# A change to a kernel

A Trainium2 kernel in Tile. Each change is traced through the code before it is run; then its result is given, and at the end why.

## The inputs

From the reference program:

~~~python
D_MODEL = 2048
BATCH = 1
SEQ = 256
DEPTH = 2
HEAD_DIM = 64
SGU_WIDTH = D_MODEL // 2
N_SGU_HEADS = SGU_WIDTH // HEAD_DIM
SGU_HEAD_DIM = SGU_WIDTH // N_SGU_HEADS
CHUNK = 128
ATTN_WIDTH = D_MODEL - SGU_WIDTH
N_Q_HEADS = ATTN_WIDTH // HEAD_DIM
N_KV_HEADS = 4
GROUP = N_Q_HEADS // N_KV_HEADS
WINDOW = 128
BLOCK = 128
NUM_BUCKETS = 32
MAX_DISTANCE = 128
IN_WIDTH = 2 * SGU_WIDTH + N_Q_HEADS * HEAD_DIM + 2 * N_KV_HEADS * HEAD_DIM
D_FF = -(-8 * D_MODEL // (3 * 256)) * 256
EPS = 1e-6
NEG_INF = -1e30
kernel_name = "hybrid_sgu_swa_sink_trunk"
_drawn_inputs = setup_inputs
def setup_inputs(seed: int = 0) -> dict:
    key = jax.random.key(seed)
    ks = jax.random.split(key, 20)
    f32 = jnp.float32
    nrm = lambda k, shape, sc: jax.random.normal(k, shape, f32) * sc
    gain = lambda k, shape: 1.0 + 0.02 * jax.random.normal(k, shape, f32)
    return {
        "x": jax.random.normal(ks[0], (BATCH, SEQ, D_MODEL), f32),
        "rel_bias": nrm(ks[1], (NUM_BUCKETS, N_Q_HEADS), 0.1),
        "norm1_g": gain(ks[2], (DEPTH, D_MODEL)),
        "w_in": nrm(ks[3], (DEPTH, D_MODEL, IN_WIDTH), D_MODEL ** -0.5),
        "sgu_norm_g": gain(ks[4], (DEPTH, N_SGU_HEADS, SGU_HEAD_DIM)),
        "sgu_w": nrm(ks[5], (DEPTH, N_SGU_HEADS, CHUNK, CHUNK), CHUNK ** -0.5),
        "sgu_b": gain(ks[6], (DEPTH, N_SGU_HEADS, CHUNK)),
        "q_norm_g": gain(ks[7], (DEPTH, HEAD_DIM)),
        "k_norm_g": gain(ks[8], (DEPTH, HEAD_DIM)),
        "sinks": nrm(ks[9], (DEPTH, N_Q_HEADS), 0.5),
        "out_norm_a": gain(ks[10], (DEPTH, SGU_WIDTH)),
        "out_norm_b": gain(ks[11], (DEPTH, ATTN_WIDTH)),
        "w_out": nrm(ks[12], (DEPTH, D_MODEL, D_MODEL), D_MODEL ** -0.5),
        "norm2_g": gain(ks[13], (DEPTH, D_MODEL)),
        "w_gate": nrm(ks[14], (DEPTH, D_MODEL, D_FF), D_MODEL ** -0.5),
        "w_up": nrm(ks[15], (DEPTH, D_MODEL, D_FF), D_MODEL ** -0.5),
        "w_down": nrm(ks[16], (DEPTH, D_FF, D_MODEL), D_FF ** -0.5),
    }
def setup_inputs(seed=0):
    import zlib
    import numpy as np
    out = dict(_drawn_inputs(seed))
    spreads = {}
    factors = {'sgu_norm_g': 7.437,
     'sgu_b': 4.959,
     'q_norm_g': 4.72,
     'k_norm_g': 4.646,
     'out_norm_a': 3.962,
     'out_norm_b': 3.755,
     'norm2_g': 3.852,
     'sinks': 5.55}
    for name, (base, spread) in spreads.items():
        noise = np.random.default_rng([zlib.crc32(name.encode()), seed]).standard_normal(out[name].shape)
        drawn = base * np.exp(spread * noise) if base else spread * noise
        out[name] = __import__('jax').numpy.asarray(drawn.astype(out[name].dtype))
    for name, factor in factors.items():
        out[name] = (out[name] * factor).astype(out[name].dtype)
    return out
~~~

## The kernel

This version passes the check below.

~~~python
import itertools
import math
from contextlib import ExitStack
import numpy as np
import concourse.bass as bass
import concourse.tile as tile
from concourse import mybir
from concourse.masks import make_identity
from concourse._compat import with_exitstack
F32 = mybir.dt.float32
F32R = mybir.dt.float32r
BF16 = mybir.dt.bfloat16
AF = mybir.ActivationFunctionType
ALU = mybir.AluOpType
AX = mybir.AxisListType
PSUM = bass.MemoryType.PSUM
DRAM = bass.MemoryType.DRAM
P = 128
D = 2048
SEQ = 256
NTOK = SEQ // P
L = 2
HD = 64
NH = 16
NKV = 4
GRP = NH // NKV
WIN = 128
NBUCKET = 32
MAXDIST = 128
SW = 1024
DFF = 5632
NB = 512
KT = D // P
EPS = 1e-6
NEG = -1e30
NI = 3584 // NB
NFF = DFF // NB
ND = D // NB
FF_GROUPS = ((0, 4), (4, 4), (8, 3))
RL = 512
WARM = 12
C_G1 = 0
C_G2 = C_G1 + KT
C_GA = C_G2 + KT
C_GB = C_GA + KT // 2
C_SB = C_GB + KT // 2
C_SK = C_SB + NH
C_QG = C_SK + NH
C_KG = C_QG + 1
C_L = C_KG + 1
@with_exitstack
def trunk(ctx, tc, x, xt, w_in, w_out, w_gate, w_up, w_down, sgu_w, sgu_g, consts,
          rel_bias, onehot, radd, out):
    nc = tc.nc
    cp = ctx.enter_context(tc.tile_pool(name="cp", bufs=1))
    wp = ctx.enter_context(tc.tile_pool(name="wp", bufs=1))
    tp = ctx.enter_context(tc.tile_pool(name="tp", bufs=8))
    zp = ctx.enter_context(tc.tile_pool(name="zp", bufs=7))
    ap = ctx.enter_context(tc.tile_pool(name="ap", bufs=2))
    sp = ctx.enter_context(tc.tile_pool(name="sp", bufs=4))
    dp = ctx.enter_context(tc.tile_pool(name="dp", bufs=1, space=DRAM))
    pa = ctx.enter_context(tc.tile_pool(name="pa", bufs=4, space=PSUM))
    pm = ctx.enter_context(tc.tile_pool(name="pm", bufs=4, space=PSUM))
    def f(t):
        return t.bitcast(F32)
    def raw_load(src, parts=1):
        raw = wp.tile([P, 4, NB], F32, tag="raw", name="raw", bufs=3)
        n = 4 // parts
        for i in range(parts):
            nc.sync.dma_start(raw[:, i * n : (i + 1) * n, :], src[:, i * n : (i + 1) * n, :])
        return raw
    def split2(raw, c):
        wh = wp.tile([P, 2, NB], F32R, tag="wh", name="wh", bufs=5)
        wl = wp.tile([P, 2, NB], F32R, tag="wl", name="wl", bufs=5)
        step = 2 if clock[0] > 1 else 1
        for j in range(0, 2, step):
            src = raw[:, 2 * c + j : 2 * c + j + step, :]
            nc.scalar.copy(wh[:, j : j + step, :], src)
            nc.vector.tensor_tensor(
                wl[:, j : j + step, :], src, f(wh[:, j : j + step, :]), ALU.subtract
            )
        return wh, wl
    clock = [0]
    serial = itertools.count()
    pending = []
    def later(delay, fn):
        pending.append((clock[0] + delay, next(serial), fn))
    def tick():
        clock[0] += 1
        due = sorted((e for e in pending if e[0] <= clock[0]), key=lambda e: e[:2])
        pending[:] = [e for e in pending if e[0] > clock[0]]
        for e in due:
            e[2]()
    def new_acc():
        return [pa.tile([P, NB], F32, tag="acc", name=f"acc{t}") for t in range(NTOK)]
    def product(srcs, pairs):
        acc = new_acc()
        n = len(srcs)
        for i, src in enumerate(srcs):
            raw = raw_load(src, 4 if clock[0] == 0 else 2 if clock[0] < 8 else 1)
            for c in range(2):
                wh, wl = split2(raw, c)
                act = pairs[2 * i + c]
                for j in range(2):
                    first = i == 0 and c == 0 and j == 0
                    last = i == n - 1 and c == 1 and j == 1
                    for t in range(NTOK):
                        ah = act[:, 0, j, t * P : (t + 1) * P]
                        al = act[:, 1, j, t * P : (t + 1) * P]
                        nc.tensor.matmul(acc[t], ah, wh[:, j, :], start=first, stop=False)
                        nc.tensor.matmul(acc[t], ah, wl[:, j, :], start=False, stop=False)
                        nc.tensor.matmul(acc[t], al, wh[:, j, :], start=False, stop=last)
                tick()
        return acc
    cst = cp.tile([P, L, C_L], F32, tag="cst", name="cst")
    nc.sync.dma_start(cst, consts)
    junk = cp.tile([P, NB], BF16, tag="junk", name="junk")
    nc.vector.memset(junk, 1.0)
    heat = pm.tile([P, NB], F32, tag="sm", name="heat")
    for i in range(WARM):
        nc.tensor.matmul(heat, junk[:, :P], junk, start=i == 0, stop=i == WARM - 1)
    mhalf = cp.tile([P, 16], F32, tag="mhalf", name="mhalf")
    nc.vector.memset(mhalf, -0.5)
    tab = cp.tile([P, 16], F32, tag="tab", name="tab")
    nc.scalar.copy(tab, mhalf)
    ident = cp.tile([P, P], F32, tag="ident", name="ident")
    make_identity(nc, ident)
    def small(shape, name):
        return sp.tile(shape, F32, tag=name, name=name)
    anchor = [None]
    def inv_rms(ss, n, width):
        ms = small([P, n], f"ms{n}")
        nc.vector.tensor_scalar(ms, ss, 1.0 / width, EPS, ALU.mult, ALU.add)
        r = small([P, n], f"ir{n}")
        anchor[0] = nc.gpsimd.tensor_tensor(r, ms, mhalf[:, :n], ALU.pow)
        return r
    def split_gain(ps, lay, col, tag):
        pair = tp.tile([P, 2, 2, SEQ], F32R, tag=tag, name=tag)
        for j in range(2):
            g = cst[:, lay, col + j : col + j + 1]
            nc.scalar.activation(pair[:, 0, j, :], ps[:, j, :], AF.Copy, scale=g)
            nc.vector.scalar_tensor_tensor(
                pair[:, 1, j, :], ps[:, j, :], g, f(pair[:, 0, j, :]), ALU.mult, ALU.subtract
            )
        return pair
    def transpose_pair(blocks):
        ps = pm.tile([P, 2, SEQ], F32, tag="sm", name="ps_t")
        for j in range(2):
            for t in range(NTOK):
                nc.tensor.transpose(
                    ps[:, j, t * P : (t + 1) * P], blocks[t][:, j * P : (j + 1) * P], ident
                )
        return ps
    def sum_sq(dst, src):
        nc.scalar.activation(junk[:, : src.free_size()], src, AF.Square, accum_out=dst)
    def finish_rms(ss, width):
        tot = small([P, 1], "tot")
        nc.vector.tensor_reduce(tot, ss, AX.X, ALU.add)
        return inv_rms(tot, 1, width)
    def head_inv(z, n):
        sq = zp.tile([P, NB], F32, tag="z", name="sq")
        nc.vector.tensor_tensor(sq[:, : n * HD], z, z, ALU.mult)
        ss = small([P, n], f"hs{n}")
        nc.vector.tensor_reduce(
            ss, sq[:, : n * HD].rearrange("p (h d) -> p h d", d=HD), AX.X, ALU.add
        )
        return inv_rms(ss, n, HD)
    def bc(a, n):
        return a.unsqueeze(2).to_broadcast([P, a.shape[1], n])
    xres = cp.tile([P, NTOK, D], F32, tag="xres", name="xres")
    rdram = dp.tile([NH, P, SEQ], F32, tag="rdram", name="rdram")
    pairs1 = []
    ss1 = [small([P, ND], "ss4") for t in range(NTOK)]
    def first_pair(p, pairs=pairs1):
        xr = zp.tile([P, 2, SEQ], F32, tag="z", name="xr")
        nc.sync.dma_start(xr, xt[:, 2 * p : 2 * p + 2, :])
        pairs.append(split_gain(xr, 0, C_G1 + 2 * p, "hT"))
    def load_x(t, h, ss=ss1):
        c = slice(h * D // 2, (h + 1) * D // 2)
        nc.sync.dma_start(xres[:, t, c], x[t * P : (t + 1) * P, c])
        for n in range(2 * h, 2 * h + 2):
            sum_sq(ss[t][:, n : n + 1], xres[:, t, n * NB : (n + 1) * NB])
    def rel_table():
        relb = cp.tile([NBUCKET, NH], F32, tag="relb", name="relb")
        nc.gpsimd.dma_start(relb, rel_bias)
        oneh = zp.tile([NBUCKET, RL], F32, tag="z", name="oneh")
        nc.gpsimd.dma_start(oneh, onehot)
        rad = zp.tile([NH, RL], F32, tag="z", name="rad")
        nc.gpsimd.dma_start(rad, radd)
        ps_r = pm.tile([NH, RL], F32, tag="sm", name="ps_r")
        nc.tensor.matmul(ps_r, relb, oneh, start=True, stop=True)
        rsb = zp.tile([NH, RL], F32, tag="z", name="rsb")
        nc.vector.tensor_tensor(rsb, ps_r, rad, ALU.add)
        rline = dp.tile([NH, RL], F32, tag="rline", name="rline")
        nc.sync.dma_start(rline, rsb)
        skew = bass.AP(
            tensor=rline.tensor, offset=rline.offset + P - 1, ap=[[RL, NH], [-1, P], [1, SEQ]]
        )
        nc.sync.dma_start(rdram, skew)
    for p in range(2):
        first_pair(p)
    for p in range(2, KT // 2):
        later(p - 1, lambda p=p: first_pair(p))
    for i in range(2 * NTOK):
        later(5 + 2 * i, lambda i=i: load_x(i // 2, i % 2))
    later(11, rel_table)
    for lay in range(L):
        layer = {}
        def in_block(nb, lay=lay, pairs=pairs1):
            return product([w_in[lay, nb, c] for c in range(4)], pairs)
        def begin(lay=lay, layer=layer, ss1=ss1):
            layer["rstd1"] = [finish_rms(ss1[t], D) for t in range(NTOK)]
            nsink = small([P, NH], "nsink")
            nc.vector.tensor_scalar(nsink, cst[:, lay, C_SK : C_SK + NH], -1.0, None, ALU.mult)
            layer["nsink"] = nsink
        zkv = []
        kT = ap.tile([P, NKV, SEQ], F32, tag="kT", name="kT", bufs=1)
        def kv_norm(acc, lay=lay, layer=layer, zkv=zkv, kT=kT):
            kd = []
            for t in range(NTOK):
                z = ap.tile([P, NB], F32, tag=f"kv{t}", name="zkv", bufs=1)
                nc.scalar.activation(z, acc[t], AF.Copy, scale=layer["rstd1"][t])
                zkv.append(z)
                inv = head_inv(z[:, : NKV * HD], NKV)
                k2 = zp.tile([P, NKV, 2, HD], F32, tag="z", name="k2")
                kin = z[:, : NKV * HD].rearrange("p (h d) -> p h d", d=HD)
                for r in range(2):
                    nc.vector.tensor_tensor(k2[:, :, r, :], kin, bc(inv, HD), ALU.mult)
                kd.append(k2.rearrange("p h r d -> p (h r d)"))
            def to_T(c):
                ps = transpose_pair([kd[t][:, 2 * c * P : (2 * c + 2) * P] for t in range(NTOK)])
                nc.vector.tensor_scalar(
                    kT[:, 2 * c : 2 * c + 2, :], ps, cst[:, lay, C_KG : C_KG + 1], None, ALU.mult
                )
            for c in range(2):
                later(5 + c, lambda c=c: to_T(c))
        qT = [
            ap.tile([P, 4, SEQ], F32, tag=f"qT{b}", name=f"qT{b}", bufs=1) for b in range(2)
        ]
        def q_norm(b, acc, lay=lay, layer=layer, qT=qT):
            qn = []
            for t in range(NTOK):
                z = zp.tile([P, NB], F32, tag="z", name="zq")
                nc.scalar.activation(z, acc[t], AF.Copy, scale=layer["rstd1"][t])
                inv = head_inv(z, 8)
                z3 = z.rearrange("p (h d) -> p h d", d=HD)
                nc.vector.tensor_tensor(z3, z3, bc(inv, HD), ALU.mult)
                qn.append(z)
            def to_T(c):
                ps = transpose_pair([qn[t][:, 2 * c * P : (2 * c + 2) * P] for t in range(NTOK)])
                nc.vector.tensor_scalar(
                    qT[b][:, 2 * c : 2 * c + 2, :], ps, cst[:, lay, C_QG : C_QG + 1], None,
                    ALU.mult,
                )
            for c in range(2):
                later(5 + c, lambda c=c: to_T(c))
        ssb = [small([P, NKV], "ss4") for t in range(NTOK)]
        ob = {}
        bias = {}
        pairs_b = [None] * NKV
        def load_bias(g, bias=bias):
            bt = ap.tile([P, GRP, SEQ], F32, tag="bias", name="bias", bufs=1)
            nc.gpsimd.dma_start(bt, rdram[g * GRP : (g + 1) * GRP].rearrange("h q k -> q h k"))
            bias[g] = bt
        def attend(g, t, par, zkv=zkv, kT=kT, qT=qT, ob=ob, bias=bias, layer=layer):
            nk = (t + 1) * P
            k0 = SEQ - nk
            nh = 2 * len(par)
            heads = [h for h in range(GRP) if h % 2 in par]
            step = heads[1] - heads[0]
            nkb = nk // P
            nsink = layer["nsink"]
            s = ap.tile([P, nh, nk], F32, tag="spt", name="s", bufs=5)
            for r in par:
                ps = pm.tile([P, 2, nk], F32, tag="sm", name="ps_s")
                for i in range(2):
                    h = g * GRP + 2 * i + r
                    nc.tensor.matmul(
                        ps[:, i, :],
                        qT[h // 8][HD * r : HD * r + HD, (h % 8) // 2, t * P : (t + 1) * P],
                        kT[HD * r : HD * r + HD, g, :nk],
                        start=True,
                        stop=True,
                    )
                nc.vector.scalar_tensor_tensor(
                    s[:, par.index(r) :: len(par), :], ps, 1.0 / math.sqrt(HD),
                    bias[g][:, r::2, k0:], ALU.mult, ALU.add,
                )
            m = small([P, nh], f"m{nh}")
            nc.vector.tensor_reduce(m, s, AX.X, ALU.max)
            hs = slice(g * GRP + heads[0], (g + 1) * GRP, step)
            nm = small([P, nh], f"nm{nh}")
            nc.vector.scalar_tensor_tensor(nm, m, -1.0, nsink[:, hs], ALU.mult, ALU.min)
            es = small([P, nh], f"es{nh}")
            nc.vector.tensor_tensor(es, nm, nsink[:, hs], ALU.subtract)
            den = small([P, nh], f"den{nh}")
            for i in range(nh):
                nc.scalar.activation(
                    s[:, i, :], s[:, i, :], AF.Exp, bias=nm[:, i : i + 1],
                    accum_out=den[:, i : i + 1],
                )
            nc.scalar.activation(es, es, AF.Exp)
            rden = small([P, nh], f"rden{nh}")
            nc.vector.tensor_tensor(rden, den, es, ALU.add)
            nc.vector.reciprocal(rden, rden)
            pt = ap.tile([P, nh * nkb, P], F32, tag="spt", name="pt", bufs=5)
            def turn():
                pst = pm.tile([P, nh * nkb, P], F32, tag="sm", name="ps_p")
                s4 = s.rearrange("p h (b k) -> p (h b) k", k=P)
                for i in range(nh * nkb):
                    nc.tensor.transpose(pst[:, i, :], s4[:, i, :], ident)
                nc.vector.tensor_copy(pt, pst)
            def weigh():
                pv = pm.tile([P, nh, HD], F32, tag="sm", name="ps_v")
                for i in range(nh):
                    for b in range(nkb):
                        nc.tensor.matmul(
                            pv[:, i, :],
                            pt[:, i * nkb + b, :],
                            zkv[b][:, (NKV + g) * HD : (NKV + g + 1) * HD],
                            start=b == 0,
                            stop=b == nkb - 1,
                        )
                if (g, t) not in ob:
                    ob[g, t] = ap.tile([P, GRP * HD], F32, tag=f"ob{t}", name="ob", bufs=1)
                o3 = ob[g, t].rearrange("p (h d) -> p h d", d=HD)
                nc.vector.tensor_tensor(o3[:, heads[0] :: step, :], pv, bc(rden, HD), ALU.mult)
            later(3, turn)
            later(5, weigh)
        def attend_end(g, lay=lay, ob=ob, ssb=ssb, pairs_b=pairs_b):
            for t in range(NTOK):
                sum_sq(ssb[t][:, g : g + 1], ob[g, t])
            ps = transpose_pair([ob[g, t] for t in range(NTOK)])
            pairs_b[g] = split_gain(ps, lay, C_GB + 2 * g, "aT")
        gate = {}
        def v_gate(b, acc, lay=lay, layer=layer, gate=gate):
            wm = ap.tile([P, 8, P], F32, tag="wm", name="wm", bufs=1)
            with tc.issue_after(layer["anchor"].ins):
                nc.gpsimd.dma_start(wm, sgu_w[lay, :, 8 * b : 8 * b + 8, :])
            nc.gpsimd.affine_select(
                out=wm, in_=wm, pattern=[[0, 8], [1, P]], compare_op=ALU.is_ge, fill=0.0,
                base=0, channel_multiplier=-1,
            )
            gb = zp.tile([P, NB], F32, tag="z", name="gb")
            nc.gpsimd.dma_start(gb, sgu_g[lay, b * NB : (b + 1) * NB].partition_broadcast(P))
            v = ap.tile([P, NTOK, NB], F32, tag="v", name="v", bufs=2)
            vh = v.rearrange("p c (h d) -> p h c d", d=HD)
            gate[b] = v
            def spatial(half):
                hs = slice(4 * half, 4 * half + 4)
                ps = pm.tile([P, 4, NTOK, HD], F32, tag="sm", name="ps_g")
                for h in range(4):
                    nc.tensor.matmul(
                        ps[:, h], wm[:, 4 * half + h, :], vh[:, 4 * half + h],
                        start=True, stop=True,
                    )
                sb = cst[:, lay, C_SB + 8 * b + 4 * half : C_SB + 8 * b + 4 * half + 4]
                for t in range(NTOK):
                    nc.vector.tensor_tensor(vh[:, hs, t], ps[:, :, t], bc(sb, HD), ALU.add)
            for t in range(NTOK):
                nc.scalar.activation(v[:, t], acc[t], AF.Gelu, scale=layer["rstd1"][t])
                inv = head_inv(v[:, t], 8)
                v3 = v[:, t].rearrange("p (h d) -> p h d", d=HD)
                nc.vector.tensor_tensor(v3, v3, bc(inv, HD), ALU.mult)
                nc.vector.tensor_tensor(v[:, t], v[:, t], gb, ALU.mult)
            for half in range(2):
                later(6 + half, lambda half=half: spatial(half))
        ssa = [small([P, 2], "ss2") for t in range(NTOK)]
        pairs_a = []
        def u_gated(b, acc, lay=lay, layer=layer, gate=gate, ssa=ssa, pairs_a=pairs_a):
            us = []
            for t in range(NTOK):
                u = zp.tile([P, NB], F32, tag="z", name="u")
                nc.scalar.activation(u, acc[t], AF.Gelu, scale=layer["rstd1"][t])
                nc.vector.tensor_tensor(u, u, gate[b][:, t], ALU.mult)
                sum_sq(ssa[t][:, b : b + 1], u)
                us.append(u)
            def to_T(c):
                ps = transpose_pair([us[t][:, 2 * c * P : (2 * c + 2) * P] for t in range(NTOK)])
                pairs_a.append(split_gain(ps, lay, C_GA + 4 * b + 2 * c, "aT"))
            for c in range(2):
                later(2 + c, lambda c=c: to_T(c))
        def norm_block(n, ss, pairs, lay, col):
            def to_T(c):
                lo = n * NB + 2 * c * P
                ps = transpose_pair([xres[:, t, lo : lo + 2 * P] for t in range(NTOK)])
                pairs.append(split_gain(ps, lay, col + 4 * n + 2 * c, "hT"))
            for c in range(2):
                later(2 + c, lambda c=c: to_T(c))
            for t in range(NTOK):
                sum_sq(ss[t][:, n : n + 1], xres[:, t, n * NB : (n + 1) * NB])
        acc_kv = in_block(6)
        if lay == 0:
            later(5, begin)
            later(5, lambda: kv_norm(acc_kv))
        else:
            begin()
            kv_norm(acc_kv)
        acc = in_block(4)
        load_bias(0)
        q_norm(0, acc)
        units = [(g, t, par) for g in range(NKV) for t, par in ((0, (0, 1)), (1, (0,)), (1, (1,)))]
        for i, (g, t, par) in enumerate(units):
            at = 6 + (9 * i) // 4
            later(at, lambda g=g, t=t, par=par: attend(g, t, par))
            if i % 3 == 2:
                if g + 1 < NKV:
                    later(at, lambda g=g: load_bias(g + 1))
                later(at + 7, lambda g=g: attend_end(g))
        layer["anchor"] = anchor[0]
        q_norm(1, in_block(5))
        for b in range(2):
            v_gate(b, in_block(2 + b))
        for b in range(2):
            u_gated(b, in_block(b))
        rstd_b = [finish_rms(ssb[t], SW) for t in range(NTOK)]
        rstd_a = [finish_rms(ssa[t], SW) for t in range(NTOK)]
        ss2 = [small([P, ND], "ss4") for t in range(NTOK)]
        pairs2 = []
        def add_part(n, pairs, chunks, rstd):
            acc = product([w_out[lay, n, c] for c in chunks], pairs)
            for t in range(NTOK):
                xs = xres[:, t, n * NB : (n + 1) * NB]
                nc.vector.scalar_tensor_tensor(xs, acc[t], rstd[t], xs, ALU.mult, ALU.add)
        for part, n in (("b", 0), ("b", 1), ("a", 0), ("a", 1), ("b", 2), ("a", 2), ("b", 3), ("a", 3)):
            if part == "b":
                add_part(n, pairs_b, (2, 3), rstd_b)
            else:
                add_part(n, pairs_a, (0, 1), rstd_a)
                norm_block(n, ss2, pairs2, lay, C_G2)
        rstd2 = [finish_rms(ss2[t], D) for t in range(NTOK)]
        ss1 = [small([P, ND], "ss4") for t in range(NTOK)]
        pairs1 = []
        for b0, cnt in FF_GROUPS:
            pairs_f = []
            def act_T(c, sg, pairs_f=pairs_f):
                ps = transpose_pair([sg[t][:, 2 * c * P : (2 * c + 2) * P] for t in range(NTOK)])
                pair = tp.tile([P, 2, 2, SEQ], F32R, tag="aT", name="aT")
                nc.scalar.copy(pair[:, 0], ps)
                nc.vector.tensor_tensor(pair[:, 1], ps, f(pair[:, 0]), ALU.subtract)
                pairs_f.append(pair)
            for b in range(b0, b0 + cnt):
                acc = product([w_gate[lay, b, c] for c in range(4)], pairs2)
                sg = []
                for t in range(NTOK):
                    s = zp.tile([P, NB], F32, tag="z", name="sg")
                    nc.scalar.activation(s, acc[t], AF.Silu, scale=rstd2[t])
                    sg.append(s)
                acc = product([w_up[lay, b, c] for c in range(4)], pairs2)
                for t in range(NTOK):
                    nc.vector.scalar_tensor_tensor(
                        sg[t], acc[t], rstd2[t], sg[t], ALU.mult, ALU.mult
                    )
                for c in range(2):
                    later(2 + c, lambda c=c, sg=sg, act_T=act_T: act_T(c, sg))
            final = b0 + cnt == NFF
            for n in range(ND):
                acc = product([w_down[lay, b, n] for b in range(b0, b0 + cnt)], pairs_f)
                for t in range(NTOK):
                    xs = xres[:, t, n * NB : (n + 1) * NB]
                    nc.vector.tensor_tensor(xs, acc[t], xs, ALU.add)
                    if final and lay == L - 1:
                        nc.sync.dma_start(out[t * P : (t + 1) * P, n * NB : (n + 1) * NB], xs)
                if final and lay < L - 1:
                    norm_block(n, ss1, pairs1, lay + 1, C_G1)
def _bucket(dist):
    n = np.maximum(dist, 0)
    exact = NBUCKET // 2
    nf = np.maximum(n, 1).astype(np.float32)
    large = exact + (
        np.log(nf / np.float32(exact)) / np.float32(math.log(MAXDIST / exact))
        * np.float32(NBUCKET - exact)
    ).astype(np.int32)
    return np.where(n < exact, n, np.minimum(large, NBUCKET - 1))
def _blocks(w):
    l, k, n = w.shape
    return np.ascontiguousarray(
        w.reshape(l, k // NB, 4, P, n // NB, NB).transpose(0, 4, 1, 3, 2, 5)
    )
def _cols(g):
    return g.reshape(-1, P).T
def kernel(**inputs):
    import concourse.bacc as bacc
    from concourse.bass_utils import run_bass_kernel_spmd
    a = {k: np.asarray(v) for k, v in inputs.items()}
    x = a["x"].reshape(SEQ, D)
    xt = x.T.reshape(KT, P, SEQ).transpose(1, 0, 2)
    consts = np.concatenate(
        [
            np.concatenate(
                [
                    _cols(a["norm1_g"][l]),
                    _cols(a["norm2_g"][l]),
                    _cols(a["out_norm_a"][l]),
                    _cols(a["out_norm_b"][l]),
                    a["sgu_b"][l].T,
                    np.broadcast_to(a["sinks"][l], (P, NH)),
                    np.concatenate([a["q_norm_g"][l]] * 2)[:, None],
                    np.concatenate([a["k_norm_g"][l]] * 2)[:, None],
                ],
                axis=1,
            )[:, None]
            for l in range(L)
        ],
        axis=1,
    )
    m = np.arange(RL)
    dist = 2 * P - 1 - m
    valid = (dist >= 0) & (dist < WIN)
    onehot = ((np.arange(NBUCKET)[:, None] == _bucket(dist)[None]) & valid[None]).astype(np.float32)
    radd = np.broadcast_to(np.where(valid, 0.0, NEG).astype(np.float32), (NH, RL))
    down = a["w_down"].reshape(L, NFF, 4, P, ND, NB).transpose(0, 1, 4, 3, 2, 5)
    arrays = {
        "x": x,
        "xt": xt,
        "w_in": _blocks(a["w_in"]),
        "w_out": _blocks(a["w_out"]),
        "w_gate": _blocks(a["w_gate"]),
        "w_up": _blocks(a["w_up"]),
        "w_down": down,
        "sgu_w": a["sgu_w"].transpose(0, 3, 1, 2),
        "sgu_g": a["sgu_norm_g"].reshape(L, SW),
        "consts": consts,
        "rel_bias": a["rel_bias"],
        "onehot": onehot,
        "radd": radd,
    }
    arrays = {f"in_{k}_dram": np.ascontiguousarray(v) for k, v in arrays.items()}
    nc = bacc.Bacc("TRN2", target_bir_lowering=False, num_devices=1)
    args = [
        nc.dram_tensor(k, v.shape, mybir.dt.from_np(v.dtype), kind="ExternalInput").ap()
        for k, v in arrays.items()
    ]
    args.append(nc.dram_tensor("out_0_dram", (SEQ, D), F32, kind="ExternalOutput").ap())
    with tile.TileContext(nc) as tc:
        trunk(tc, *args)
    r = run_bass_kernel_spmd(nc, [arrays], core_ids=[0])
    return r.results[0]["out_0_dram"].reshape(1, SEQ, D)
~~~

## The check

Each version is built for the chip and then run in the instruction-level simulator with its race detector on. The run must end, and the outputs must be finite and agree with the reference within bounds. A version can fail by a data race, a semaphore race, a deadlock, NaN or inf, wrong values, a read of memory that it has not written, or a refusal by the build. The simulator fills memory that was never written with NaN and refuses most reads of bytes that still belong to an earlier tile. Tile gives a tile its slot at its first write; tiles of one tag take their slots in the order in which the code first writes them, while other ready work may be reordered; a deadlock over slots is found when the kernel is built.

## Change 1, to the kernel above

~~~diff
--- before.py
+++ after.py
@@ -36,7 +36,12 @@
 NI = 3584 // NB
 NFF = DFF // NB
 ND = D // NB
-FF_GROUPS = ((0, 4), (4, 4), (8, 3))
+S_BLOCKS = (1, 3, 5, 7, 8, 9, 10)
+STD_ORDER = (
+    ("gu", 0), ("gu", 2), ("down", (0, 1)), ("gu", 4), ("down", (2, 3)), ("gu", 6),
+    ("down", (4, 5)), ("down", (6, 7)), ("down", (8, 9)), ("down", (10,)),
+)
+STD_SHARE = 1.42
 RL = 512
 WARM = 12
 C_G1 = 0
@@ -55,26 +60,27 @@
     cp = ctx.enter_context(tc.tile_pool(name="cp", bufs=1))
     wp = ctx.enter_context(tc.tile_pool(name="wp", bufs=1))
     tp = ctx.enter_context(tc.tile_pool(name="tp", bufs=8))
-    zp = ctx.enter_context(tc.tile_pool(name="zp", bufs=7))
+    zp = ctx.enter_context(tc.tile_pool(name="zp", bufs=8))
     ap = ctx.enter_context(tc.tile_pool(name="ap", bufs=2))
     sp = ctx.enter_context(tc.tile_pool(name="sp", bufs=4))
     dp = ctx.enter_context(tc.tile_pool(name="dp", bufs=1, space=DRAM))
     pa = ctx.enter_context(tc.tile_pool(name="pa", bufs=4, space=PSUM))
-    pm = ctx.enter_context(tc.tile_pool(name="pm", bufs=4, space=PSUM))
+    pd = ctx.enter_context(tc.tile_pool(name="pd", bufs=2, space=PSUM))
+    pm = ctx.enter_context(tc.tile_pool(name="pm", bufs=2, space=PSUM))
     def f(t):
         return t.bitcast(F32)
     def raw_load(src, parts=1):
-        raw = wp.tile([P, 4, NB], F32, tag="raw", name="raw", bufs=3)
-        n = 4 // parts
+        raw = wp.tile([P, 2, NB], F32, tag="raw", name="raw", bufs=6)
+        n = 2 // parts
         for i in range(parts):
             nc.sync.dma_start(raw[:, i * n : (i + 1) * n, :], src[:, i * n : (i + 1) * n, :])
         return raw
-    def split2(raw, c):
-        wh = wp.tile([P, 2, NB], F32R, tag="wh", name="wh", bufs=5)
-        wl = wp.tile([P, 2, NB], F32R, tag="wl", name="wl", bufs=5)
+    def split2(raw):
+        wh = wp.tile([P, 2, NB], F32R, tag="wh", name="wh", bufs=4)
+        wl = wp.tile([P, 2, NB], F32R, tag="wl", name="wl", bufs=4)
         step = 2 if clock[0] > 1 else 1
         for j in range(0, 2, step):
-            src = raw[:, 2 * c + j : 2 * c + j + step, :]
+            src = raw[:, j : j + step, :]
             nc.scalar.copy(wh[:, j : j + step, :], src)
             nc.vector.tensor_tensor(
                 wl[:, j : j + step, :], src, f(wh[:, j : j + step, :]), ALU.subtract
@@ -85,38 +91,45 @@
     pending = []
     def later(delay, fn):
         pending.append((clock[0] + delay, next(serial), fn))
-    def tick():
-        clock[0] += 1
+    def tick(w=1.0):
+        clock[0] += w
         due = sorted((e for e in pending if e[0] <= clock[0]), key=lambda e: e[:2])
         pending[:] = [e for e in pending if e[0] > clock[0]]
         for e in due:
             e[2]()
-    def new_acc():
-        return [pa.tile([P, NB], F32, tag="acc", name=f"acc{t}") for t in range(NTOK)]
+    def new_acc(pool=pa, tag="acc"):
+        return [pool.tile([P, NB], F32, tag=tag, name=f"{tag}{t}") for t in range(NTOK)]
+    turns = itertools.count()
+    def small_ps(shape, name):
+        pool, tag = ((pm, "sm"), (pd, "dacc"))[next(turns) % 2]
+        return pool.tile(shape, F32, tag=tag, name=name)
+    def mm3(acc, ah, al, wh, wl, first, last):
+        nc.tensor.matmul(acc, ah, wh, start=first, stop=False)
+        nc.tensor.matmul(acc, ah, wl, start=False, stop=False)
+        nc.tensor.matmul(acc, al, wh, start=False, stop=last)
+    def unit(src, acts, acc, first, last):
+        raw = raw_load(src, 2 if clock[0] < 4 else 1)
+        wh, wl = split2(raw)
+        for j in range(2):
+            act, aj = acts[j]
+            for t in range(NTOK):
+                ts = slice(t * P, (t + 1) * P)
+                mm3(
+                    acc[t], act[:, 0, aj, ts], act[:, 1, aj, ts], wh[:, j, :], wl[:, j, :],
+                    first and j == 0, last and j == 1,
+                )
+        tick()
     def product(srcs, pairs):
         acc = new_acc()
         n = len(srcs)
         for i, src in enumerate(srcs):
-            raw = raw_load(src, 4 if clock[0] == 0 else 2 if clock[0] < 8 else 1)
-            for c in range(2):
-                wh, wl = split2(raw, c)
-                act = pairs[2 * i + c]
-                for j in range(2):
-                    first = i == 0 and c == 0 and j == 0
-                    last = i == n - 1 and c == 1 and j == 1
-                    for t in range(NTOK):
-                        ah = act[:, 0, j, t * P : (t + 1) * P]
-                        al = act[:, 1, j, t * P : (t + 1) * P]
-                        nc.tensor.matmul(acc[t], ah, wh[:, j, :], start=first, stop=False)
-                        nc.tensor.matmul(acc[t], ah, wl[:, j, :], start=False, stop=False)
-                        nc.tensor.matmul(acc[t], al, wh[:, j, :], start=False, stop=last)
-                tick()
+            unit(src, [(pairs[i], 0), (pairs[i], 1)], acc, i == 0, i == n - 1)
         return acc
     cst = cp.tile([P, L, C_L], F32, tag="cst", name="cst")
     nc.sync.dma_start(cst, consts)
     junk = cp.tile([P, NB], BF16, tag="junk", name="junk")
     nc.vector.memset(junk, 1.0)
-    heat = pm.tile([P, NB], F32, tag="sm", name="heat")
+    heat = small_ps([P, NB], "heat")
     for i in range(WARM):
         nc.tensor.matmul(heat, junk[:, :P], junk, start=i == 0, stop=i == WARM - 1)
     mhalf = cp.tile([P, 16], F32, tag="mhalf", name="mhalf")
@@ -143,8 +156,8 @@
                 pair[:, 1, j, :], ps[:, j, :], g, f(pair[:, 0, j, :]), ALU.mult, ALU.subtract
             )
         return pair
-    def transpose_pair(blocks):
-        ps = pm.tile([P, 2, SEQ], F32, tag="sm", name="ps_t")
+    def transpose_pair(blocks, ps=None):
+        ps = small_ps([P, 2, SEQ], "ps_t") if ps is None else ps
         for j in range(2):
             for t in range(NTOK):
                 nc.tensor.transpose(
@@ -187,7 +200,7 @@
         nc.gpsimd.dma_start(oneh, onehot)
         rad = zp.tile([NH, RL], F32, tag="z", name="rad")
         nc.gpsimd.dma_start(rad, radd)
-        ps_r = pm.tile([NH, RL], F32, tag="sm", name="ps_r")
+        ps_r = small_ps([NH, RL], "ps_r")
         nc.tensor.matmul(ps_r, relb, oneh, start=True, stop=True)
         rsb = zp.tile([NH, RL], F32, tag="z", name="rsb")
         nc.vector.tensor_tensor(rsb, ps_r, rad, ALU.add)
@@ -207,18 +220,19 @@
     for lay in range(L):
         layer = {}
         def in_block(nb, lay=lay, pairs=pairs1):
-            return product([w_in[lay, nb, c] for c in range(4)], pairs)
+            return product([w_in[lay, nb, c] for c in range(KT // 2)], pairs)
         def begin(lay=lay, layer=layer, ss1=ss1):
             layer["rstd1"] = [finish_rms(ss1[t], D) for t in range(NTOK)]
             nsink = small([P, NH], "nsink")
             nc.vector.tensor_scalar(nsink, cst[:, lay, C_SK : C_SK + NH], -1.0, None, ALU.mult)
             layer["nsink"] = nsink
         zkv = []
-        kT = ap.tile([P, NKV, SEQ], F32, tag="kT", name="kT", bufs=1)
+        kT = ap.tile([P, NKV, SEQ], F32, tag="big", name="kT", bufs=8)
         def kv_norm(acc, lay=lay, layer=layer, zkv=zkv, kT=kT):
             kd = []
-            for t in range(NTOK):
-                z = ap.tile([P, NB], F32, tag=f"kv{t}", name="zkv", bufs=1)
+            zz = ap.tile([P, NTOK, NB], F32, tag="big", name="zkv", bufs=8)
+            for t in range(NTOK):
+                z = zz[:, t]
                 nc.scalar.activation(z, acc[t], AF.Copy, scale=layer["rstd1"][t])
                 zkv.append(z)
                 inv = head_inv(z[:, : NKV * HD], NKV)
@@ -235,7 +249,7 @@
             for c in range(2):
                 later(5 + c, lambda c=c: to_T(c))
         qT = [
-            ap.tile([P, 4, SEQ], F32, tag=f"qT{b}", name=f"qT{b}", bufs=1) for b in range(2)
+            ap.tile([P, 4, SEQ], F32, tag="big", name=f"qT{b}", bufs=8) for b in range(2)
         ]
         def q_norm(b, acc, lay=lay, layer=layer, qT=qT):
             qn = []
@@ -259,7 +273,7 @@
         bias = {}
         pairs_b = [None] * NKV
         def load_bias(g, bias=bias):
-            bt = ap.tile([P, GRP, SEQ], F32, tag="bias", name="bias", bufs=1)
+            bt = ap.tile([P, GRP, SEQ], F32, tag="big", name="bias", bufs=8)
             nc.gpsimd.dma_start(bt, rdram[g * GRP : (g + 1) * GRP].rearrange("h q k -> q h k"))
             bias[g] = bt
         def attend(g, t, par, zkv=zkv, kT=kT, qT=qT, ob=ob, bias=bias, layer=layer):
@@ -270,9 +284,9 @@
             step = heads[1] - heads[0]
             nkb = nk // P
             nsink = layer["nsink"]
-            s = ap.tile([P, nh, nk], F32, tag="spt", name="s", bufs=5)
+            s = ap.tile([P, nh, nk], F32, tag="spt", name="s", bufs=4)
             for r in par:
-                ps = pm.tile([P, 2, nk], F32, tag="sm", name="ps_s")
+                ps = small_ps([P, 2, nk], "ps_s")
                 for i in range(2):
                     h = g * GRP + 2 * i + r
                     nc.tensor.matmul(
@@ -303,15 +317,15 @@
             rden = small([P, nh], f"rden{nh}")
             nc.vector.tensor_tensor(rden, den, es, ALU.add)
             nc.vector.reciprocal(rden, rden)
-            pt = ap.tile([P, nh * nkb, P], F32, tag="spt", name="pt", bufs=5)
+            pt = ap.tile([P, nh * nkb, P], F32, tag="spt", name="pt", bufs=4)
             def turn():
-                pst = pm.tile([P, nh * nkb, P], F32, tag="sm", name="ps_p")
+                pst = small_ps([P, nh * nkb, P], "ps_p")
                 s4 = s.rearrange("p h (b k) -> p (h b) k", k=P)
                 for i in range(nh * nkb):
                     nc.tensor.transpose(pst[:, i, :], s4[:, i, :], ident)
                 nc.vector.tensor_copy(pt, pst)
             def weigh():
-                pv = pm.tile([P, nh, HD], F32, tag="sm", name="ps_v")
+                pv = small_ps([P, nh, HD], "ps_v")
                 for i in range(nh):
                     for b in range(nkb):
                         nc.tensor.matmul(
@@ -334,7 +348,7 @@
             pairs_b[g] = split_gain(ps, lay, C_GB + 2 * g, "aT")
         gate = {}
         def v_gate(b, acc, lay=lay, layer=layer, gate=gate):
-            wm = ap.tile([P, 8, P], F32, tag="wm", name="wm", bufs=1)
+            wm = ap.tile([P, 8, P], F32, tag="big", name="wm", bufs=8)
             with tc.issue_after(layer["anchor"].ins):
                 nc.gpsimd.dma_start(wm, sgu_w[lay, :, 8 * b : 8 * b + 8, :])
             nc.gpsimd.affine_select(
@@ -343,12 +357,12 @@
             )
             gb = zp.tile([P, NB], F32, tag="z", name="gb")
             nc.gpsimd.dma_start(gb, sgu_g[lay, b * NB : (b + 1) * NB].partition_broadcast(P))
-            v = ap.tile([P, NTOK, NB], F32, tag="v", name="v", bufs=2)
+            v = ap.tile([P, NTOK, NB], F32, tag="big", name="v", bufs=8)
             vh = v.rearrange("p c (h d) -> p h c d", d=HD)
             gate[b] = v
             def spatial(half):
                 hs = slice(4 * half, 4 * half + 4)
-                ps = pm.tile([P, 4, NTOK, HD], F32, tag="sm", name="ps_g")
+                ps = small_ps([P, 4, NTOK, HD], "ps_g")
                 for h in range(4):
                     nc.tensor.matmul(
                         ps[:, h], wm[:, 4 * half + h, :], vh[:, 4 * half + h],
@@ -380,11 +394,39 @@
                 pairs_a.append(split_gain(ps, lay, C_GA + 4 * b + 2 * c, "aT"))
             for c in range(2):
                 later(2 + c, lambda c=c: to_T(c))
-        def norm_block(n, ss, pairs, lay, col):
+        def combine(ps, lay, col, ext):
+            g = zp.tile([P, 2, SEQ], F32, tag="z", name="g")
+            for j in range(2):
+                nc.scalar.activation(
+                    g[:, j, :], ps[:, j, :], AF.Copy, scale=cst[:, lay, col + j : col + j + 1]
+                )
+            pair = tp.tile([P, 2, 2, SEQ], F32R, tag="hT", name="hT")
+            nc.scalar.copy(pair[:, 0], g)
+            nc.vector.tensor_tensor(pair[:, 1], g, f(pair[:, 0]), ALU.subtract)
+            q = g.rearrange("p j (t c) -> p (j t) c", t=NTOK)
+            e = zp.tile([P, 4, P], F32, tag="z", name="e")
+            nc.vector.tensor_tensor(
+                e[:, 0:2, :], q[:, 0::3, :], q[:, 1:2, :].to_broadcast([P, 2, P]), ALU.subtract
+            )
+            nc.vector.scalar_tensor_tensor(
+                e[:, 2, :], e[:, 0, :], -1.0, q[:, 3, :], ALU.mult, ALU.subtract
+            )
+            nc.vector.scalar_tensor_tensor(
+                e[:, 3, :], e[:, 2, :], -1.0, q[:, 2, :], ALU.mult, ALU.subtract
+            )
+            x = ap.tile([P, 2, 4, P], F32R, tag="big", name="ext", bufs=8)
+            nc.scalar.copy(x[:, 0], e)
+            nc.vector.tensor_tensor(x[:, 1], e, f(x[:, 0]), ALU.subtract)
+            ext.append(x)
+            return pair
+        def norm_block(n, ss, pairs, lay, col, ext=None):
             def to_T(c):
                 lo = n * NB + 2 * c * P
                 ps = transpose_pair([xres[:, t, lo : lo + 2 * P] for t in range(NTOK)])
-                pairs.append(split_gain(ps, lay, col + 4 * n + 2 * c, "hT"))
+                at = col + 4 * n + 2 * c
+                pairs.append(
+                    split_gain(ps, lay, at, "hT") if ext is None else combine(ps, lay, at, ext)
+                )
             for c in range(2):
                 later(2 + c, lambda c=c: to_T(c))
             for t in range(NTOK):
@@ -417,6 +459,7 @@
         rstd_a = [finish_rms(ssa[t], SW) for t in range(NTOK)]
         ss2 = [small([P, ND], "ss4") for t in range(NTOK)]
         pairs2 = []
+        ext2 = []
         def add_part(n, pairs, chunks, rstd):
             acc = product([w_out[lay, n, c] for c in chunks], pairs)
             for t in range(NTOK):
@@ -424,38 +467,127 @@
                 nc.vector.scalar_tensor_tensor(xs, acc[t], rstd[t], xs, ALU.mult, ALU.add)
         for part, n in (("b", 0), ("b", 1), ("a", 0), ("a", 1), ("b", 2), ("a", 2), ("b", 3), ("a", 3)):
             if part == "b":
-                add_part(n, pairs_b, (2, 3), rstd_b)
+                add_part(n, pairs_b, range(4, 8), rstd_b)
             else:
-                add_part(n, pairs_a, (0, 1), rstd_a)
-                norm_block(n, ss2, pairs2, lay, C_G2)
+                add_part(n, pairs_a, range(4), rstd_a)
+                norm_block(n, ss2, pairs2, lay, C_G2, ext2)
         rstd2 = [finish_rms(ss2[t], D) for t in range(NTOK)]
+        nrstd2 = []
+        for t in range(NTOK):
+            nr = small([P, 1], "nr")
+            nc.vector.tensor_scalar(nr, rstd2[t], -1.0, None, ALU.mult)
+            nrstd2.append(nr)
         ss1 = [small([P, ND], "ss4") for t in range(NTOK)]
         pairs1 = []
-        for b0, cnt in FF_GROUPS:
-            pairs_f = []
-            def act_T(c, sg, pairs_f=pairs_f):
-                ps = transpose_pair([sg[t][:, 2 * c * P : (2 * c + 2) * P] for t in range(NTOK)])
-                pair = tp.tile([P, 2, 2, SEQ], F32R, tag="aT", name="aT")
-                nc.scalar.copy(pair[:, 0], ps)
-                nc.vector.tensor_tensor(pair[:, 1], ps, f(pair[:, 0]), ALU.subtract)
-                pairs_f.append(pair)
-            for b in range(b0, b0 + cnt):
-                acc = product([w_gate[lay, b, c] for c in range(4)], pairs2)
-                sg = []
-                for t in range(NTOK):
-                    s = zp.tile([P, NB], F32, tag="z", name="sg")
-                    nc.scalar.activation(s, acc[t], AF.Silu, scale=rstd2[t])
-                    sg.append(s)
-                acc = product([w_up[lay, b, c] for c in range(4)], pairs2)
-                for t in range(NTOK):
-                    nc.vector.scalar_tensor_tensor(
-                        sg[t], acc[t], rstd2[t], sg[t], ALU.mult, ALU.mult
-                    )
-                for c in range(2):
-                    later(2 + c, lambda c=c, sg=sg, act_T=act_T: act_T(c, sg))
-            final = b0 + cnt == NFF
+        pairs_f = {}
+        def act_T(b, c, sg, pairs_f=pairs_f):
+            ps = pm.tile([P, 2, SEQ], F32, tag="sm", name="ps_f")
+            transpose_pair([sg[t][:, 2 * c * P : (2 * c + 2) * P] for t in range(NTOK)], ps)
+            pair = tp.tile([P, 2, 2, SEQ], F32R, tag="aT", name="aT")
+            nc.scalar.copy(pair[:, 0], ps)
+            nc.vector.tensor_tensor(pair[:, 1], ps, f(pair[:, 0]), ALU.subtract)
+            pairs_f.setdefault(b, []).append(pair)
+        def act_later(b, sg, act_T=act_T):
+            for c in range(2):
+                later(2 + c, lambda c=c: act_T(b, c, sg))
+        def seven(b, lay=lay, pairs2=pairs2, ext2=ext2, act_later=act_later):
+            bank = [pa.tile([P, NB], F32, tag="acc", name=f"m{i}") for i in range(4)]
+            def s_unit(raw, m, i, op, first, last):
+                wh, wl = split2(raw)
+                for j in range(2):
+                    ah, al = (op(2 * i + j, h) for h in range(2))
+                    mm3(bank[m], ah, al, wh[:, j, :], wl[:, j, :], first and j == 0, last and j == 1)
+                tick(0.5)
+            def a_op(k, t):
+                return lambda p, h: pairs2[p][:, h, k, t * P : (t + 1) * P]
+            def e_op(n):
+                return lambda p, h: ext2[p][:, h, n, :]
+            kept = []
+            for i in range(4):
+                b12 = raw_load(w_up[lay, b, i, 0])
+                b11 = raw_load(w_gate[lay, b, i, 0])
+                b22 = raw_load(w_up[lay, b, i, 1])
+                t1 = wp.tile([P, 2, NB], F32, tag="raw", name="t1", bufs=6)
+                t2 = ap.tile([P, 2, NB], F32, tag="spt", name="t2", bufs=4)
+                first, last = i == 0, i == 3
+                s_unit(b11, 0, i, a_op(0, 0), first, last)
+                yield 0.5
+                nc.vector.tensor_tensor(t1, b11, b12, ALU.add)
+                nc.vector.tensor_tensor(t2, t1, b22, ALU.add)
+                nc.vector.tensor_tensor(b12, b12, b22, ALU.add)
+                s_unit(t1, 1, i, e_op(1), first, last)
+                yield 0.5
+                s_unit(t2, 3, i, e_op(2), first, last)
+                yield 0.5
+                s_unit(b12, 2, i, e_op(0), first, last)
+                yield 0.5
+                kept.append(t2)
+            m1 = zp.tile([P, NB], F32, tag="z", name="m1")
+            nc.scalar.copy(m1, bank[0])
+            u1 = zp.tile([P, NB], F32, tag="z", name="u1")
+            nc.vector.tensor_tensor(u1, bank[3], m1, ALU.add)
+            c22 = zp.tile([P, NB], F32, tag="z", name="c22")
+            nc.vector.tensor_tensor(c22, bank[2], u1, ALU.add)
+            nc.vector.tensor_tensor(c22, bank[1], c22, ALU.add)
+            yield "turn"
+            for i in range(4):
+                b21 = raw_load(w_gate[lay, b, i, 1])
+                b22 = raw_load(w_up[lay, b, i, 1])
+                last = i == 3
+                s_unit(b21, 0, i, a_op(1, 0), False, last)
+                yield 0.5
+                nc.vector.tensor_tensor(kept[i], kept[i], b21, ALU.add)
+                s_unit(kept[i], 2, i, a_op(1, 1), False, last)
+                yield 0.5
+                s_unit(b22, 1, i, e_op(3), False, last)
+                yield 0.5
+            sg = [zp.tile([P, NB], F32, tag="z", name="sg") for t in range(NTOK)]
+            nc.scalar.activation(sg[0], bank[0], AF.Silu, scale=rstd2[0])
+            nc.vector.tensor_tensor(sg[1], bank[2], u1, ALU.add)
+            nc.scalar.activation(sg[1], sg[1], AF.Silu, scale=rstd2[1])
+            nc.vector.tensor_tensor(u1, bank[1], u1, ALU.add)
+            for t, c in ((0, u1), (1, c22)):
+                nc.vector.scalar_tensor_tensor(sg[t], c, nrstd2[t], sg[t], ALU.mult, ALU.mult)
+            act_later(b, sg)
+            yield "turn"
+        seven_done = [False]
+        def s_stream(seven=seven):
+            for b in S_BLOCKS:
+                yield from seven(b)
+        def even(b, w, lay=lay, pairs2=pairs2):
+            acc = new_acc(pd, "dacc")
+            for i in range(4):
+                for q in range(2):
+                    acts = [(pairs2[2 * i + j], q) for j in range(2)]
+                    unit(w[lay, b, i, q], acts, acc, i == 0 and q == 0, i == 3 and q == 1)
+                    yield True
+            return acc
+        def gate_up(b, even=even, act_later=act_later):
+            acc = yield from even(b, w_gate)
+            sg = []
+            for t in range(NTOK):
+                s = zp.tile([P, NB], F32, tag="z", name="sg")
+                nc.scalar.activation(s, acc[t], AF.Silu, scale=rstd2[t])
+                sg.append(s)
+            acc = yield from even(b, w_up)
+            for t in range(NTOK):
+                nc.vector.scalar_tensor_tensor(
+                    sg[t], acc[t], rstd2[t], sg[t], ALU.mult, ALU.mult
+                )
+            act_later(b, sg)
+        def down(blocks, final, lay=lay, pairs_f=pairs_f, norm_block=norm_block, ss1=ss1, pairs1=pairs1):
             for n in range(ND):
-                acc = product([w_down[lay, b, n] for b in range(b0, b0 + cnt)], pairs_f)
+                while any(len(pairs_f.get(b, [])) < 2 for b in blocks):
+                    yield False
+                acc = new_acc() if seven_done[0] else new_acc(pd, "dacc")
+                for k, b in enumerate(blocks):
+                    for c in range(2):
+                        pair = pairs_f[b][c]
+                        unit(
+                            w_down[lay, b, n, c], [(pair, 0), (pair, 1)], acc,
+                            k == 0 and c == 0, k == len(blocks) - 1 and c == 1,
+                        )
+                        yield True
                 for t in range(NTOK):
                     xs = xres[:, t, n * NB : (n + 1) * NB]
                     nc.vector.tensor_tensor(xs, acc[t], xs, ALU.add)
@@ -463,6 +595,22 @@
                         nc.sync.dma_start(out[t * P : (t + 1) * P, n * NB : (n + 1) * NB], xs)
                 if final and lay < L - 1:
                     norm_block(n, ss1, pairs1, lay + 1, C_G1)
+        def std_stream(gate_up=gate_up, down=down):
+            for k, (kind, what) in enumerate(STD_ORDER):
+                if kind == "gu":
+                    yield from gate_up(what)
+                else:
+                    yield from down(what, k == len(STD_ORDER) - 1)
+        other = std_stream()
+        owed = 0.0
+        for said in s_stream():
+            owed = max(owed, 2.0) if said == "turn" else owed + said * STD_SHARE
+            while owed >= 1.0 and next(other, False):
+                owed -= 1.0
+        seven_done[0] = True
+        for went in other:
+            if not went:
+                tick()
 def _bucket(dist):
     n = np.maximum(dist, 0)
     exact = NBUCKET // 2
@@ -475,8 +623,11 @@
 def _blocks(w):
     l, k, n = w.shape
     return np.ascontiguousarray(
-        w.reshape(l, k // NB, 4, P, n // NB, NB).transpose(0, 4, 1, 3, 2, 5)
+        w.reshape(l, k // (2 * P), 2, P, n // NB, NB).transpose(0, 4, 1, 3, 2, 5)
     )
+def _parities(w):
+    l, k, n = w.shape
+    return w.reshape(l, k // (4 * P), 2, 2, P, n // NB, NB).transpose(0, 5, 1, 3, 4, 2, 6)
 def _cols(g):
     return g.reshape(-1, P).T
 def kernel(**inputs):
@@ -509,14 +660,14 @@
     valid = (dist >= 0) & (dist < WIN)
     onehot = ((np.arange(NBUCKET)[:, None] == _bucket(dist)[None]) & valid[None]).astype(np.float32)
     radd = np.broadcast_to(np.where(valid, 0.0, NEG).astype(np.float32), (NH, RL))
-    down = a["w_down"].reshape(L, NFF, 4, P, ND, NB).transpose(0, 1, 4, 3, 2, 5)
+    down = a["w_down"].reshape(L, NFF, 2, 2, P, ND, NB).transpose(0, 1, 5, 2, 4, 3, 6)
     arrays = {
         "x": x,
         "xt": xt,
         "w_in": _blocks(a["w_in"]),
         "w_out": _blocks(a["w_out"]),
-        "w_gate": _blocks(a["w_gate"]),
-        "w_up": _blocks(a["w_up"]),
+        "w_gate": _parities(a["w_gate"]),
+        "w_up": _parities(a["w_up"]),
         "w_down": down,
         "sgu_w": a["sgu_w"].transpose(0, 3, 1, 2),
         "sgu_g": a["sgu_norm_g"].reshape(L, SW),
~~~

### Trace

1. The diff in order:
   - Constants: `S_BLOCKS`, `STD_ORDER` and `STD_SHARE` replace `FF_GROUPS`.
   - Pools: `z` goes from 7 to 8. PSUM becomes `pa` 4, `pd` 2 (tag `dacc`) and `pm` 2 (tag `sm`). `raw` is now 6 x [P,2,NB]; `wh`/`wl` are 4 each.
   - `tick(w)`, `small_ps`, `mm3` and `unit` are new, and `product` is rewritten.
   - `kT`, `zkv`, `qT`, `bias`, `wm`, `v` and the new `ext` share tag `big`, 8 slots. `spt` has 4 slots.
   - `combine` and `norm_block(..., ext)` are new, as are `nrstd2`, `seven`, `even`, `gate_up`, `down` and the interleaving loop.
   - Host: `_blocks`, `_parities` and the `down` layout.

2. Host layouts. `_parities` splits k as 512i + 256a + 128q + p and gives `[l, nb, i, q, p, a, n]`, so `w_gate[lay,b,i,q]` slot `j` is k tile 2(2i+j)+q. `even` reads `pairs2[2 * i + j]` at parity `q`, the same tile. `_blocks` chunk c holds tiles 2c and 2c+1, matching `pairs[i]`. `w_out` chunks 4..7 start at row 1024, the attention half. `w_down` comes out as `[L,b,n,c,P,j,NB]`. All agree.

3. Does the seven-product algebra hold? In `combine`, q0=A11, q1=A21, q2=A12, q3=A22. Then e0=A11-A21, e1=A22-A21, e2=A21-A11-A22 and e3=A11+A22-A21-A12. With B11, B21 gate and B12, B22 up:
   - `u1` = A11B11 + e2(B11+B12+B22).
   - `c22` = bank2 + bank1 + u1 = -(A21B12+A22B22).
   - bank0 ends as A11B11+A12B21.
   - bank2 + u1 = A21B11+A22B21.
   - bank1 + u1 = -(A11B12+A12B22).

   The negative results meet `nrstd2`. Values are right.

4. Accumulation continues after `stop=True` and a mid-read. The Trainium skill's PSUM page says `last_mm` has no observable effect and that a synchronised partial read is allowed. Each of the four banks holds one group, so no `start` clears another's bits.

5. SBUF per partition in bytes: hT 32768, aT 32768, raw 24576, wh 16384, wl 16384, z 16384, big 32768, spt 16384; sum 188416. `ob` 2048 and `xres` 16384 give 206848. junk, ident, mhalf, tab, relb and cst add about 2400. Small tiles: 22 tags x 4 x 32 plus `nsink` 256 make 3072. The total is about 212320 against about 208 KiB (224 KiB less the 16 KiB carveout). It fits narrowly. PSUM is 4+2+2 = 8 banks.

6. Slots of `big`. At clock 40, after `load_bias(3)`, the live tiles are kT, zkv, qT1, bias, v0, wm1, v1: 7 of 8. The first `ext` is written near clock 70, after the last gate read at 56. Eight `ext` tiles then fill the tag exactly, until the sevens end. This closes.

7. Slots of `aT`. Per seven the standard stream gets 11+2+8+2 = 23 units. Blocks 1, 3, 5, 7, 8 arrive near units 23, 46, 69, 92, 115. The downs run at 32-48, 64-80, 96-112, 112-128. At 46 blocks 0..3 are live (8 tiles); at 96 blocks 4..7 (8). Block 8 arrives after 112. This closes.

8. `raw` and `spt`: the pinned `b12` holds one slot until its own split, while each standard load releases on its own split. The four `t2` tiles fill `spt` and free in order in the second phase. No cycle.

9. Now `pd`, two slots. `small_ps` alternates: `((pm, "sm"), (pd, "dacc"))[next(turns) % 2]`. `even` opens `new_acc(pd, "dacc")`, two tiles held through 8 units. Can a `small_ps` call fall inside that span? `act_T` takes `pm` explicitly, so it does not. `norm_block` calls `transpose_pair([...])` with no `ps`, so it does go through `small_ps`.

10. The timing is set by the last `norm_block(3, ss2, pairs2, ...)`, at clock T. It queues `to_T(0)` at T+2 and `to_T(1)` at T+3. No tick lies between this and the FFN loop. By hand:
    - First `s_unit`: clock T+0.5, `owed` 0.71, nothing.
    - Second `s_unit`: clock T+1, `owed` 1.42. `gate_up(0)` starts; `unit` writes dacc0 and dacc1 by its matmuls, then `tick()` moves to T+2 and fires `to_T(0)`. `owed` is 0.42.
    - Third `s_unit`: T+2.5, `owed` 1.13; another standard unit ticks to T+3.5 and fires `to_T(1)`.

    Both calls come after both accumulators' first writes.

11. Which pool do the two calls take? They are consecutive on `turns`, with no other `small_ps` user pending: attention and gating finished long before, and the earlier norm blocks fired during later `w_out` products. So exactly one lands on `dacc`, whatever the parity. It is the third tile of a two-slot tag.

12. Can dacc0 or dacc1 be released without it? They are released after the `AF.Silu` reads of `acc`, which follow `even(0, w_gate)` at i == 3. That trip reads `pairs2[6]` and `pairs2[7]`. These are written by `combine` from the two transposes, one of which sits in the waiting `dacc` tile. So the transpose waits for the accumulator slot, the accumulator's last matmuls wait for the pair, and the pair waits for the transpose.

13. Does reordering escape it? Tiles of one tag are first written in code order, so the accumulators take their slots before the transpose tile. Other ready work does not free either slot. The cycle is in the data itself.

14. Elsewhere, at layer end, `down((10,))` runs with `seven_done` set and takes `pa`, so its `norm_block` transposes find `dacc` free. The fault is at the `w_out` to FFN boundary, already in layer 0.

15. Weighing: the algebra, layouts and space close. The two-slot `dacc` cycle is independent of schedule and parity and would be found while slots are assigned at build. The forecast is a slot deadlock.

Verdict before the run: it deadlocks (chance of passing: 4 in 100).

### Result

The version deadlocked.

~~~text
DeadlockException: Deadlock detected!
Tile ps_t_2820 (needed by I-2821, InstMatmult from kernel.py::163) is waiting for a slot of tag 'dacc' of pool 'pd' (bufs=2); all of that tag's slots are held by dacc0_2754, dacc1_2755.
Tile wh_3103 (needed by I-3105, InstTensorCopy from kernel.py::84) is waiting for a slot of tag 'wh' (without tag= or offset=, a tile's tag is its name) of pool 'wp' (bufs=4); all of that tag's slots are held by wh_3004, wh_3042, wh_3066, wh_3084.
Tile raw_3212 (needed by I-3213, InstDMACopy from kernel.py::76) is waiting for a slot of tag 'raw' (without tag= or offset=, a tile's tag is its name) of pool 'wp' (bufs=6); all of that tag's slots are held by raw_3058, raw_3123, raw_3151, raw_3176, raw_3194, t1_3064.
If the tiles on a line above must be live at the same time, raise bufs= for their tag or give some of them another tag.
  line 686, in kernel: with tile.TileContext(nc) as tc:
~~~

## Trying a fix

Steps 9 to 12 found this: `ps_t_2820` is the `norm_block` transpose, and `dacc0_2754` and `dacc1_2755` are `even(0, w_gate)`'s accumulators. The `wh` and `raw` lines are queues stalled behind it. The transposes need a pool that no accumulator holds; `pm` serves, as in `act_T`.

~~~diff
--- before.py
+++ after.py
@@ -423,5 +423,6 @@
             def to_T(c):
                 lo = n * NB + 2 * c * P
-                ps = transpose_pair([xres[:, t, lo : lo + 2 * P] for t in range(NTOK)])
+                ps = pm.tile([P, 2, SEQ], F32, tag="sm", name="ps_n")
+                transpose_pair([xres[:, t, lo : lo + 2 * P] for t in range(NTOK)], ps)
                 at = col + 4 * n + 2 * c
                 pairs.append(
~~~

Every `norm_block` transpose now takes `sm`, whose two slots hold only short-lived tiles, so none waits for a `dacc` accumulator. No space is added. Recounted in code order, `aT` and `big` peak at exactly 8 of 8 and `spt` at 4 of 4, which closes. What remains is a fault that the deadlock hid: the banks resumed after `stop=True`, or the rounding of the seven-product form. Chance of passing: 83 in 100.

The patched version stopped with an error in the simulator.

~~~text
RuntimeError: I-3220: start=False matmul into m0_2719 outside an open accumulation group in that PSUM bank (none started, already stopped, or the data belongs to another group): missing start=True?
~~~

### A second try, on top of the first

The first fault is gone; a second that it hid now shows. The message says that a `start=False` matmul, I-3220, enters `m0_2719`, a bank of `seven`, with no group open. The first four trips end with `last = i == 3`, which gives `stop=True` and closes banks 0, 1 and 2; the second loop's `s_unit(..., False, last)` resumes them. Step 4 argued from the chip, where `last_mm` has no effect, but the check keeps group state. Banks 1 and 2 carry the same slip. Leaving the groups open would close it only if reads of an open group pass. Fresh groups need no such read: the second loop starts anew, and the first partial sums wait in SBUF: `m1`, `v1` = bank 2 + `u1`, and `u1` plus bank 1.

~~~diff
--- before.py
+++ after.py
@@ -529,6 +529,8 @@
             nc.vector.tensor_tensor(u1, bank[3], m1, ALU.add)
             c22 = zp.tile([P, NB], F32, tag="z", name="c22")
-            nc.vector.tensor_tensor(c22, bank[2], u1, ALU.add)
-            nc.vector.tensor_tensor(c22, bank[1], c22, ALU.add)
+            v1 = zp.tile([P, NB], F32, tag="z", name="v1")
+            nc.vector.tensor_tensor(v1, bank[2], u1, ALU.add)
+            nc.vector.tensor_tensor(c22, bank[1], v1, ALU.add)
+            nc.vector.tensor_tensor(u1, bank[1], u1, ALU.add)
             yield "turn"
             for i in range(4):
@@ -536,14 +538,15 @@
                 b22 = raw_load(w_up[lay, b, i, 1])
                 last = i == 3
-                s_unit(b21, 0, i, a_op(1, 0), False, last)
+                s_unit(b21, 0, i, a_op(1, 0), i == 0, last)
                 yield 0.5
                 nc.vector.tensor_tensor(kept[i], kept[i], b21, ALU.add)
-                s_unit(kept[i], 2, i, a_op(1, 1), False, last)
+                s_unit(kept[i], 2, i, a_op(1, 1), i == 0, last)
                 yield 0.5
-                s_unit(b22, 1, i, e_op(3), False, last)
+                s_unit(b22, 1, i, e_op(3), i == 0, last)
                 yield 0.5
-            sg = [zp.tile([P, NB], F32, tag="z", name="sg") for t in range(NTOK)]
-            nc.scalar.activation(sg[0], bank[0], AF.Silu, scale=rstd2[0])
-            nc.vector.tensor_tensor(sg[1], bank[2], u1, ALU.add)
+            sg = [m1, v1]
+            nc.vector.tensor_tensor(m1, bank[0], m1, ALU.add)
+            nc.scalar.activation(sg[0], m1, AF.Silu, scale=rstd2[0])
+            nc.vector.tensor_tensor(v1, bank[2], v1, ALU.add)
             nc.scalar.activation(sg[1], sg[1], AF.Silu, scale=rstd2[1])
             nc.vector.tensor_tensor(u1, bank[1], u1, ALU.add)
~~~

Every group in `seven` now opens with `start=True`, and each bank is read only after `stop=True`. Four `z` tiles (`m1`, `u1`, `v1`, `c22`) live through the second loop, and the standard stream's gate adds two: 6 of 8, because `m1` and `v1` double as `sg`. The sums equal those of step 3 apart from the rounding of a separate add. What remains is mainly the error bounds, or a later fault still unseen. Chance of passing: 86 in 100.

The patched version passed the check.

The run confirms that both faults are mended for the check; the patched version was not run on a chip. The first hunk alone removed the deadlock. The hunks in `seven` ran only together, so none is proven alone, and leaving the groups open stays untested. The patch gives up the alternation of `norm_block` transposes over two pools and the continued accumulation in PSUM; the seven products and the interleaved streams stay.

## Why change 1 failed

Two rules decide. A tile that runs short of slots must not be needed for the release of every tile that holds one; this follows from the message and Tile's first-write slot order. Before the change, accumulators lived in `pa` and scratch tiles in `pm`, so no scratch tile could wait for a slot that an accumulator held.

The second rule comes from the simulator's message: a matmul with `start=False`, issued as `mm3` issues it here, needs an accumulation group still open in its bank. Before the change, `product` set `stop` only on its last matmul and read `acc` only after it, so no group was resumed. On a chip, by step 4, the stop flag itself has no observable effect; the objection there is the check's, and the patch cures that fault for the check.

On a chip. The build stops while the instructions are being ordered, so no program exists and nothing reaches a chip.

The trace in hindsight. The forecast of a slot deadlock was right, and steps 10 to 12 decided it. Step 4 misled: its account of the chip may stand, but the check refuses accumulation continued after `stop=True`, and the deadlock at build hid that until the first try. The patched version starts new groups, so its pass does not test the continuation. It does bear out the values of step 3 within the check's bounds, and shows that the slots of steps 5 to 8 suffice. Step 7 counts too many `aT` tiles at 46: in code order the last read of block 0 comes just before the first tile of block 3 is written. Eight are live at 69, with blocks 2 to 5, so its bound stands. Step 8 closed `raw` by argument without a count, and the trace never counted the live tiles of `z`.

To carry over. When short-lived tiles are given a tag that also holds long-lived ones, as `dacc` holds accumulators, list every tile of that tag that can come while all its slots are held, those of deferred callbacks included, and check whether all the holders need that tile's result before they are released. Where a sum is resumed after `stop=True`, judge it by the check's rule for groups as well as by the chip's flags.
